# A change to a kernel

A Trainium2 kernel in raw Bass. Each change is traced through the code before it is run; then its result is given, and at the end why.

## The inputs

From the reference program:

~~~python
D_MODEL = 1024
BATCH = 1
SEQ = 256
DEPTH = 2
EXPAND = 2
D_INNER = EXPAND * D_MODEL
N_MEM = 256
EPS = 1e-6
NEG = -1e30
BIG = 1e30
POOL_WINDOWS = (2, 4, 8, 16)
POOL_WIDTH = 3 * D_INNER // 8
POOL_GROUP = POOL_WIDTH // len(POOL_WINDOWS)
RET_HEADS = 4
RET_DK = 128
RET_DV = 192
RET_CHUNK = 128
ROPE_BASE = 10000.0
MEM_HEADS = 4
MEM_DH = 128
MEM_WIDTH = MEM_HEADS * MEM_DH
NSA_HEADS = 12
NSA_KV = 2
NSA_HPG = NSA_HEADS // NSA_KV
NSA_DH = 128
CMP_BLOCK = 32
CMP_STRIDE = 16
CMP_HIDDEN = 256
SLC_BLOCK = 64
SLC_TOPK = 8
WINDOW = 512
NSA_QBLOCK = 32
REL_BUCKETS = 32
REL_MAX_DIST = 128
EVEN_SPLITS = (POOL_WIDTH, RET_HEADS * RET_DK, RET_HEADS * RET_DK, RET_HEADS * RET_DV, MEM_WIDTH, D_INNER)
ODD_SPLITS = (NSA_HEADS * NSA_DH,) + (NSA_KV * NSA_DH,) * 6 + (3 * NSA_HEADS, MEM_WIDTH, D_INNER)
EVEN_COLS = sum(EVEN_SPLITS)
ODD_COLS = sum(ODD_SPLITS)
GRID_W = 64
NA_HEADS = 8
NA_HEAD_DIM = 64
NA_WIN_ROWS = 8
NA_WIN_COLS = 16
MLA_HEADS = 8
MLA_Q_RANK = 384
def setup_inputs(seed=0):
    out = dict(first_inputs(seed))
    for name, value in second_inputs(seed + 1).items():
        if name != "x":
            out[name + "_2"] = value
    return out
def setup_inputs(seed=0):
    import zlib
    import numpy as np
    out = dict(_drawn_inputs(seed))
    spreads = {}
    factors = {'mem_norm_g': 8.0,
     'od_cmp_pe': 3.039,
     'od_cmp_b1': 8.0,
     'norm_mix_2': 7.392,
     'na_rpb_2': 6.171,
     'mla_q_norm_2': 8.0,
     'mla_kv_norm_2': 8.0,
     'norm_moe_2': 3.784,
     'norm_ple_2': 178.154,
     'norm_final_2': 181.211}
    for name, (base, spread) in spreads.items():
        noise = np.random.default_rng([zlib.crc32(name.encode()), seed]).standard_normal(out[name].shape)
        drawn = base * np.exp(spread * noise) if base else spread * noise
        out[name] = __import__('jax').numpy.asarray(drawn.astype(out[name].dtype))
    for name, factor in factors.items():
        out[name] = (out[name] * factor).astype(out[name].dtype)
    return out
~~~

## The kernel

This version passes the check below. Parts that the changes do not touch are left out, as marked.

~~~python
from contextlib import ExitStack
import numpy as np
import concourse.bass as bass
from concourse import mybir
ALU = mybir.AluOpType
ACT = mybir.ActivationFunctionType
F32 = mybir.dt.float32
AX = mybir.AxisListType.X
P = 128
T = 256
TT = T // P
D = 1024
KC = D // P
EPS = 1e-6
NEG = -1e30
RING = 12
SLOT = 2048
RH, RDK, RDV = 4, 128, 192
HALFV = RDV // 2
# ... lines 20 to 26 left out
BIASW = 384
LAYERS = 2
NAH, NAD = 8, 64
NADR, NADC = 15, 31
GRIDW = 64
# ... lines 32 to 37 stand in the diff
GROWS = GC_L + LAYERS * GL
def const_arrays():
    i = np.arange(P)
    cols = [np.eye(P, dtype=np.float32)]
    at = {"ident": (0, P)}
    def put(name, a):
        a = np.asarray(a, np.float32).reshape(P, -1)
        at[name] = (sum(c.shape[1] for c in cols), a.shape[1])
# ... lines 46 to 74 left out
    big = 16 + (np.log(np.maximum(n, 1).astype(np.float32) / 16) / np.log(128 / 16) * 16).astype(np.int32)
# ... lines 76 to 81 left out
class Steps:
    def __init__(self, eng, sem):
        self.eng, self.sem, self.base, self.n, self.saved = eng, sem, 0, 0, []
    def link(self, ins):
        self.n += 1
        ins.then_inc(self.sem, 1)
        self.eng.wait_ge(self.sem, self.base + self.n)
    def enter(self, i, stride):
        self.saved.append((self.base, self.n, stride))
        self.base, self.n = self.base + self.n + i * stride, 0
    def leave(self, trips):
        base, n, stride = self.saved.pop()
        assert self.n == stride, ("steps of a loop's body", self.n, stride)
        self.base, self.n = base, n + trips * stride
class Ring:
    def __init__(self):
        self.n, self.extra, self.saved = 0, 0, []
    def next(self):
        n = self.n
        self.n += 1
        return n % RING, n // RING + 1 + self.extra, n
    def enter(self, i, units):
        assert units % RING == 0
        self.saved.append((self.n, self.extra, units))
        self.extra = self.extra + i * (units // RING)
    def leave(self, trips):
        start, extra, units = self.saved.pop()
        assert self.n - start == units, ("units of a loop's body", self.n - start, units)
        self.n, self.extra = start + units * trips, extra
def attention(heads, fill, s="S", t="T", v="V"):
    fill = list(fill)
    take = lambda: [fill.pop(0)] if fill else []
# ... lines 114 to 159 left out
    before = len(range(b, len(FIRST_TASKS), PBANKS))
# ... lines 161 to 184 left out
MOE_UNITS = 12
PLE_UNITS = [u for e in PLE_G for u in units_of(e)]
def slots_of(units, start=0):
    at = {}
    for u in units:
        at[u] = start
# ... lines 191 to 226 left out
def build(nc, a, out, at):
    ctx = ExitStack()
    with ctx:
        def sem(name):
            return ctx.enter_context(nc.semaphore(name))
        start = (nc.sbuf_base + 31) // 32 * 32
        ring = ctx.enter_context(nc.sbuf_tensor("ring", [P, RING * SLOT], F32))
        WORDS = 28500
        big = ctx.enter_context(nc.sbuf_tensor("big", [P, WORDS], F32))
# ... lines 236 to 238 left out
        banks = [ctx.enter_context(nc.psum_tensor(f"bank{i}", [P, 512], F32)) for i in range(8)]
# ... lines 240 to 243 left out
        def take(words):
            top[0] += words
            assert top[0] <= WORDS, top[0]
            return top[0] - words
        def view(off, rows, *dims, start=0):
            n = int(np.prod(dims))
            v = big[start:start + rows, off:off + n]
            if len(dims) == 1:
                return v
            names = "abcd"[:len(dims)]
            return v.rearrange(f"p ({' '.join(names)}) -> p {' '.join(names)}",
                               **{c: d for c, d in zip(names, dims)})
# ... lines 256 to 260 left out
        uT_at = top[0]
# ... lines 262 to 267 left out
        def con(name):
            o, n = at[name]
            return big[:, con_at + o:con_at + o + n]
        ident = con("ident")
        gT_at = take(GROWS)
        gT = view(gT_at, P, GROWS)
        gl = view(take(GL), P, GL)
# ... lines 275 to 332 left out
        na_at = take(3072)
        naq, nak, nav = (view(na_at + 1024 * i, P, *d) for i, d in enumerate([(4, T), (4, T), (TT, 512)]))
        mlT = view(na_at, P, 4, T)
        B_at = take(4096)
        B = view(B_at, P, NAH, TT, T)
        KT, QT = view(B_at, MLN + MLR, MLH, T), view(B_at + 2048, MLN + MLR, MLH, T)
        F_at = take(NAH * NBIAS)
        Fb = view(F_at, P, NAH, NBIAS)
        Q = view(F_at, P, TT, MLH, MLN + MLR)
        ql, kvl = view(take(TT * QR), P, TT, QR), view(take(TT * KVR), P, TT, KVR)
        lnq, lnkv = view(take(3 * T), P, 3, T), view(G_at + 18 * T, P, 2, T)
        mlv = view(na_at + 1024, P, TT, 512)
        naT = view(take(1024), P, 4, T)
# ... lines 346 to 363 stand in the diff
        perow = view(arena + 128, 64, P)
        table = view(G_at + 8 * T, BUCKETS + 1, NH)
        hot = view(G_at + 8 * T + 16, BUCKETS + 1, 512)
        brow = view(G_at + 10 * T + 16, NH, 512)
        consts_in, mem_in, x_in, rows_in, table_in = (sem(n) for n in ("consts_in", "mem_in", "x_in", "rows_in", "table_in"))
        decay_in, biasrow_out, biasT_in, finalg_in, lastg_in = (
            sem(n) for n in ("decay_in", "biasrow_out", "biasT_in", "finalg_in", "lastg_in"))
        rpb_out, biastile_out = sem("rpb_out"), sem("biastile_out")
        side_in = sem("side_in")
        lo_ready = sem("weights_low")
        heads_low = sem("heads_low")
        uTh_ready = sem("uT_high")
        units_in = [sem(f"unit_in{s}") for s in range(RING)]
        begun = sem("weights_begun")
        rows_clear, setup_psum, setup_sb = sem("rows_clear"), sem("setup_psum"), sem("setup_sb")
        norm_ss, norm_rstd, u_ready = sem("norm_ss"), sem("norm_rstd"), sem("u_ready")
        uT_psum, uT_ready = sem("uT_psum"), sem("uT_ready")
        proj_done = sem("proj_done")
        evict = [sem(f"evicted{b}") for b in range(PBANKS)]
        tanh_ready = sem("tanh_ready")
        sc_done, negmax, exp_done, recip_done = sem("scores_done"), sem("negmax"), sem("exp_done"), sem("recip_done")
        probs_ready, pT_psum, pT_ready, pv_done, pv_read = (
            sem(n) for n in ("probs_ready", "pT_psum", "pT_ready", "pv_done", "pv_read"))
        n_sc, n_read, n_max, n_exp, n_fac, n_probs, n_tp, n_pT, n_pv, n_y = (
            sem("nsa_" + n) for n in ("scores", "scores_read", "max", "exp", "factor", "probs", "pT_psum", "pT", "pv", "y"))
        qkT_psum, qkT_ready = sem("qkT_psum"), sem("qkT_ready")
        r_sc, r_att, r_o, r_var, r_rstd, r_on, r_tp, r_y = (
            sem("ret_" + n) for n in ("scores", "att", "o", "var", "rstd", "on", "oT_psum", "y"))
        pooled_ready = sem("pooled")
        c_x, c_h, c_hs, c_hT, c_z, c_s, c_out, c_ready = (
            sem(n) for n in ("cmp_x", "cmp_hidden", "cmp_hidden_sb", "cmp_hiddenT", "cmp_z", "cmp_silu", "cmp_psum", "cmp_ready"))
        nabias, lat_ss, lat_rstd, lat_ready, krr_ready = (
            sem(n) for n in ("na_bias", "latent_ss", "latent_rstd", "latent_ready", "krope_ready"))
        gl_ready, ln_psum, ln_ready, qrope, QT_psum, QT_ready, merged = (
            sem(n) for n in ("layer_gains", "lnT_psum", "lnT_ready", "q_rope", "QT_psum", "QT_ready", "merged"))
# ... lines 399 to 408 stand in the diff
        x_ple = sem("x_embedded")
        y_out, stored = sem("y_out"), sem("stored")
        def done(eng, ins, s, n):
            ins.then_inc(s, 1)
            eng.wait_ge(s, n)
        waited = sem("waited")
        def stand(eng):
            eng.sem_inc(waited, 1)
# ... lines 417 to 419 left out
        def wait_done(eng, l, name, i):
            eng.wait_ge(proj_done, done_count(l, task_at(l, name, i)[0]))
        def wait_evicted(eng, l, name, i):
            _, b, n = task_at(l, name, i)
            eng.wait_ge(evict[b], n)
# ... lines 425 to 453 left out
        def wait_norm_src(eng, l, j):
            if l is None:
                eng.wait_ge(*[(mem_in, 16), (x_in, 16), (x_ready, 4), (x_ready, 8)][j])
                if j:
                    eng.wait_ge(uT_psum, 4 * min(j, 3))
            elif j == 0:
                eng.wait_ge(x_ple, TT + 4 * l)
# ... lines 461 to 467 stand in the diff
                "o_gate": lambda i: (P, 2 * i)}
        GATES = [t for t in FIRST_TASKS if t[0] in G_OF]
        block = ctx.enter_context(nc.Block())
        @block.sync
        def _(sp):
            sp.dma_start(memx, a["mem"][0].rearrange("(t p) d -> p t d", p=P)).then_inc(mem_in, 16)
            sp.dma_start(x, a["x"][0].rearrange("(t p) d -> p t d", p=P)).then_inc(x_in, 16)
            sp.wait_ge(rows_in, 16 * 15)
# ... lines 476 to 484 left out
            def load(src, rows, *dims, split=False):
                s, rnd, n = w.next()
                if n >= RING:
                    sp.wait_ge(begun, n - RING + 2 + (rnd - n // RING - 1) * RING)
                sp.dma_start(slot_view(s, rows, *dims), src).then_inc(units_in[s], 16)
                if split:
                    w.next()
# ... lines 492 to 495 left out
            for unit in FIRST_UNITS:
# ... lines 497 to 520 left out
                if unit == ("o_kc", 0):
                    wait_done(sp, None, "o_mv", 1)
                    g = a["final_g"]
                    sp.dma_start(finalg, bass.AP(g.tensor, 0, [[0, P], [1, D]])).then_inc(finalg_in, 16)
            def flat(m, *lead):
                return m.rearrange("l e d f -> (l e d) f") if len(m.shape) == 4 else m.rearrange("l d f -> (l d) f")
            def rows_of(m, l, n, r0, rows, c0, cols):
                return flat(m)[bass.ds(l * n + r0, rows), c0:c0 + cols]
            def tall_l(m, l, n, c0, cols, r0=0, rows=None, split=False):
# ... lines 530 to 535 stand in the diff
                    name, i = unit[0], unit[1]
                    if name == "ql":
                        tall_l(a["w_in_2"], l, D, l_off[name] + 192 * i, 192, split=True)
                    elif name == "kr":
                        tall_l(a["w_in_2"], l, D, l_off[name], MLR, split=True)
                    elif name in l_off:
                        tall_l(a["w_in_2"], l, D, l_off[name] + 256 * i, 256, split=True)
                    elif name == "wq":
                        tall_l(a["mla_wq_up_2"], l, QR, 384 * i, 384)
                    elif name == "wkv":
                        tall_l(a["mla_wkv_up_2"], l, KVR, 512 * i, 512)
                    elif name == "pw":
                        tall_l(a["ple_w_2"], l, 256, 256 * i, 256)
                    elif name in ("ya", "yb"):
# ... lines 550 to 566 stand in the diff
            sp.wait_ge(x_ready, 4 * (2 + LAYERS))
            g = a["norm_final_2"]
            sp.dma_start(lastg, bass.AP(g.tensor, 0, [[0, P], [1, D]])).then_inc(lastg_in, 16)
            sp.wait_ge(y_out, 2)
            sp.dma_start(out[0].rearrange("(t p) d -> p t d", p=P), x).then_inc(stored, 16)
            sp.wait_ge(stored, 16)
        @block.tensor
        def _(pe):
            mm = nc.tensor.matmul
            w = Ring()
            class Unit:
                before = 1
                def __init__(s, l=None, split=None):
                    s.slot, rnd, _ = w.next()
                    if split:
                        if split in HEADS:
                            pe.wait_ge(heads_low, HEADS.index(split) + 1 + l * len(HEADS))
                        else:
                            pe.wait_ge(lo_ready, split_at(l, split) + 1)
                        s.high = w.next()[0]
                    else:
                        pe.wait_ge(units_in[s.slot], 16 * rnd)
                    s.first, s.step = True, Unit.before
                    Unit.before = 2 if split else 1
                def at(s, rows, *dims):
                    v = ring[0:rows, s.slot * SLOT:s.slot * SLOT + int(np.prod(dims))]
                    return v.rearrange("p (a b) -> p a b", a=dims[0])
                def parts(s, n):
                    return [slot_words(x_, KC * n, ring_r).rearrange("p (a b) -> p a b", a=KC) for x_ in (s.slot, s.high)]
                def mark(s, ins):
                    if s.first:
                        if s.step:
                            ins.then_inc(begun, s.step)
                        s.first = False
                    return ins
            unit = [None]
            def tr(dst, src):
                rows = src.shape[0]
                return nc.tensor.transpose(dst, src, ident[0:rows, 0:rows])
# ... lines 606 to 644 left out
            def project(l, name, i):
# ... lines 646 to 654 left out
                bank, U = banks[b], unit[0]
# ... lines 656 to 669 left out
                elif name == "pool":
                    pe.wait_ge(pooled_ready, i + 1)
                    wv = U.at(HALFV, 8, 2 * HALFV)
                    ins = feat(bank, 2 * HALFV, pooled[:, 2 * i:2 * i + 2, :], 2, wv=wv[:, 2 * i:2 * i + 2, :])
                elif name == "wq":
                    wv = U.at(P, 3, 384)
# ... lines 676 to 678 left out
                elif name == "wkv":
                    wv = U.at(P, 2, 512)
                    if i % 3 < 2:
                        for hh in range(2):
                            c0 = (2 * (i % 3) + hh) * P
# ... lines 684 to 706 left out
            def scores(l, h, i, kind):
                bank = banks[3 + h % 2]
# ... lines 709 to 791 left out
            def out_proj(l, j):
# ... lines 793 to 808 left out
                for i, (_, rows) in enumerate(OUT_ROWS[j]):
# ... lines 810 to 813 left out
                    U = Unit()
# ... lines 815 to 818 left out
                    wv = U.at(rows, 2, D)
# ... lines 820 to 831 left out
            tr(banks[3][:, P:P + 64], perow).then_inc(setup_psum, 1)
            for j, plan in enumerate((EVEN, ODD)):
                kind = "eo"[j]
                P_, _ = (e_P, e_pT) if j == 0 else (o_P, o_pT)
                for entry in plan:
# ... lines 837 to 843 left out
                    elif what == "bias":
                        pe.wait_ge(table_in, 32)
                        pe.wait_ge(setup_sb, 2)
                        mm(banks[3][0:NH, :], table, hot, start=True, stop=True).then_inc(setup_psum, 1)
# ... lines 848 to 900 left out
                    elif what == "cmp":
# ... lines 902 to 904 left out
                        for kv in range(2):
                            pe.wait_ge(c_x, kv + 1)
                            for part in range(4):
                                U = Unit()
                                wv = U.at(P, KC, 256)
# ... lines 910 to 922 left out
                    elif what == "cmpO":
                        U = Unit()
                        wv = U.at(P, 4, P)
# ... lines 926 to 958 left out
            with pe.Fori(0, LAYERS) as l:
# ... lines 960 to 962 left out
                for entry in LAYER:
# ... lines 964 to 992 left out
                    elif what == "QT":
# ... lines 994 to 998 left out
                        for hh in range(2):
                            for t in range(TT):
                                ins = tr(banks[5 + h % 2][0:MLN + MLR, hh * T + t * P:hh * T + (t + 1) * P],
                                         Q[:, t, 2 * h + hh, :])
                        ins.then_inc(QT_psum, 1)
                    elif what == "pT":
                        for k in range(2):
                            for t in range(TT):
                                ins = tr(banks[3][:, k * T + t * P:k * T + (t + 1) * P], ptile[:, t, k * P:(k + 1) * P])
                        ins.then_inc(ple_pT, 1)
                    elif what == "out":
                        out_proj(l, 2)
                for entry in PLE_W[:2]:
# ... lines 1012 to 1018 stand in the diff
                                 start=k == 0, stop=k == KC - 1)
                ins.then_inc(rt_psum, 1)
                pe.wait_ge(aff_ready, l + 1)
                for t in range(TT):
                    ins = tr(banks[5][0:NE, t * P:(t + 1) * P], aff[:, t, :])
# ... lines 1024 to 1027 left out
                stand(pe)
                for t in range(TT):
                    ins = tr(banks[5][:, T + t * NE:T + (t + 1) * NE], tk[4][:, t * P:(t + 1) * P])
                ins.then_inc(rankT, 1)
                for _, name, i in PLE_W[-3:]:
# ... lines 1033 to 1083 stand in the diff
                    project(l, *entry[1:])
                w.leave(LAYERS)
        @block.scalar
        def _(act):
            A = nc.scalar.activation
            act.dma_start(big[:, con_at:con_at + ncon], a["consts"]).then_inc(consts_in, 16)
            act.wait_ge(rows_clear, 2)
            def rows(name, r0, n, off, w=P):
                src = bass.AP(a[name].tensor, off, [[w, n], [1, w]])
                act.dma_start(grow[r0:r0 + n, 0:w], src).then_inc(rows_in, 16)
            rows("mem_norm_g", GC_MEM, KC, 0)
# ... lines 1095 to 1106 left out
            def norm_in(l, j, src):
                wait_norm_src(act, l, j)
                A(u[:, 0, :], src[:, 0, :], ACT.Square, accum_out=ss[:, 0:1]).then_inc(norm_ss, 1)
                act.wait_ge(norm_rstd, norm_at(l, j) + 1)
                A(u[:, 0, :], src[:, 0, :], ACT.Copy, scale=rstd[:, 0:1]).then_inc(u_ready, 1)
            def split(l, name, i):
                unit = (name, i)
                s0, rnd, _ = slot_at(l, unit)
                s1, _, free = slot_at(l, unit, True)
                act.wait_ge(units_in[s0], 16 * rnd)
                if free is not None:
                    act.wait_ge(begun, free)
                n = words_of(name, i)
                A(slot_words(s1, n, ring_r), slot_words(s0, n), ACT.Copy).then_inc(units_in[s1], 16)
            def norm_high(l, j, gains):
                for b in (2, 3):
                    act.wait_ge(uT_psum, 4 * normT_at(l, j) + b + 1)
                    for k in (2 * b, 2 * b + 1):
                        A(uTh_r[:, k, :], banks[4 + b][:, (k % 2) * T:(k % 2 + 1) * T], ACT.Copy,
                          scale=gains[:, k:k + 1]).then_inc(uTh_ready, 1)
            def norm_out(l, j, dst, gains):
                for b in (2, 3):
                    act.wait_ge(uT_psum, 4 * normT_at(l, j) + b + 1)
                    for k in (2 * b, 2 * b + 1):
                        A(dst[:, k, :], banks[4 + b][:, (k % 2) * T:(k % 2 + 1) * T], ACT.Copy,
                          scale=gains[:, k:k + 1]).then_inc(uT_ready, 1)
            def copy(dst, src, s):
                return A(dst, src, ACT.Copy).then_inc(s, 1)
# ... lines 1135 to 1154 left out
            def evacuate(l, name, i):
                bank = bank_of(l, name, i)
                b = bank[:, :].rearrange("p (t c) -> p t c", t=2)
                if name in G_OF:
# ... lines 1159 to 1163 left out
                    A(th[0:r, gi % 2], b[0:r], ACT.Tanh, scale=0.5).then_inc(tanh_ready, 1)
# ... lines 1165 to 1207 left out
            for j, plan in enumerate((EVEN_PLAN, ODD_PLAN)):
                P_, pT_ = (e_P, e_pT) if j == 0 else (o_P, o_pT)
                for entry in plan:
# ... lines 1211 to 1253 left out
                    elif what == "cmpT":
                        act.wait_ge(c_hT, 1)
                        for n in range(4):
# ... lines 1257 to 1259 left out
                            A(ct[:, n, 0:30], cz[:, n, 0:30], ACT.Tanh, scale=0.5).then_inc(c_z, 1)
                    elif what == "cmpO":
                        act.wait_ge(c_out, 1)
                        A(kcmp[:, 0:30], banks[7][:, 0:30], ACT.Copy, scale=0.5).then_inc(c_ready, 1)
                        A(vcmp, banks[7][0:NCMP, P:3 * P].rearrange("p (g c) -> p g c", g=2), ACT.Copy,
                          scale=0.5).then_inc(c_ready, 1)
# ... lines 1266 to 1274 left out
                    elif what == "NT":
# ... lines 1276 to 1279 left out
                        copy(view(pa, P, 512), banks[5][:, :], n_pT)
                        act.wait_ge(n_tp, 2 * h + 2)
                        copy(view(pa + 512, P, 256), banks[6][:, 0:256], n_pT)
                        copy(view(pa + 768, NCMP, 256), banks[6][0:NCMP, 256:512], n_pT)
            wait_norm_src(act, None, 3)
            A(u[:, 0, :], x[:, 0, :], ACT.Square, accum_out=ss[:, 0:1]).then_inc(norm_ss, 1)
            with act.Fori(0, LAYERS) as l:
                split(l, *HEADS[0])
                norm_in(l, 0, x)
                split(l, *HEADS[1])
                act.wait_ge(rpb_out, 16 * 2 * LAYERS)
# ... lines 1291 to 1296 stand in the diff
                for entry in LAYER_PLAN:
                    what, h = entry[0], entry[1]
                    if what == "proj":
                        evacuate(l, *entry[1:])
                    elif what == "split":
# ... lines 1302 to 1307 left out
                    elif what == "QT":
                        act.wait_ge(QT_psum, 4 * l + h + 1)
                        copy(QT[:, 2 * h:2 * h + 2, :],
# ... lines 1311 to 1314 left out
                norm_out(l, 1, uT, gl[:, 8:])
                act.wait_ge(rt_max, l + 1)
                for t in range(TT):
                    A(aff[:, t, :], banks[4][:, t * NE:(t + 1) * NE], ACT.Exp, bias=rt[:, t:t + 1],
# ... lines 1319 to 1334 stand in the diff
                norm_high(l, 2, gl[:, 16:])
                for entry in PLE_PLAN:
                    if entry[0] == "split":
                        split(l, *entry[1:])
# ... lines 1339 to 1341 left out
            A(u[:, 0, :], x[:, 0, :], ACT.Square, accum_out=ss[:, 0:1]).then_inc(norm_ss, 1)
        @block.vector
        def _(dve):
            V = nc.vector
            steps = Steps(dve, v_step)
            def norm_stats(l, j, src):
                wait_norm_src(dve, l, j)
                V.tensor_tensor_reduce(out=u[:, 1, :], in0=src[:, 1, :], in1=src[:, 1, :], scale=1.0, scalar=0.0,
                                       op0=ALU.mult, op1=ALU.add, accum_out=ss[:, 1:2]).then_inc(norm_ss, 1)
# ... lines 1351 to 1380 left out
            def split(l, name, i):
                s0, _, _ = slot_at(l, (name, i))
                s1, rnd, _ = slot_at(l, (name, i), True)
                dve.wait_ge(units_in[s1], 16 * rnd)
# ... lines 1385 to 1393 left out
            def rope_half(o1, o2, x1, x2, cos, sin, signal):
# ... lines 1395 to 1400 left out
                V.tensor_tensor(o2, t4[2], t4[3], ALU.add).then_inc(signal, 1)
# ... lines 1402 to 1405 left out
            def evacuate_task(l, name, i):
                bank = bank_of(l, name, i)
# ... lines 1408 to 1441 left out
                elif name in ("ya", "yb"):
# ... lines 1443 to 1448 left out
                    if name == "yb":
                        wait_evicted(dve, l, "yb", i)
                        V.tensor_tensor(G[:, 2 * i:2 * i + 2, :], G[:, 2 * i:2 * i + 2, :], g, ALU.add).then_inc(merged, 1)
# ... lines 1452 to 1462 left out
                elif name == "pg":
# ... lines 1464 to 1468 left out
                    V.scalar_tensor_tensor(out=x[:, :, cols], in0=th[:, i % 2], scalar=0.5, in1=x[:, :, cols],
                                           op0=ALU.mult, op1=ALU.add).then_inc(x_ple, 1)
# ... lines 1471 to 1479 left out
            def add_out(l, j):
                for c in range(4):
                    dve.wait_ge(wout_done, 4 * out_at(l, j) + c + 1)
                    xs = x[:, c // 2, (c % 2) * 512:(c % 2 + 1) * 512]
# ... lines 1484 to 1486 left out
            for j, plan in enumerate((EVEN_PLAN, ODD_PLAN_V)):
                for entry in plan:
# ... lines 1489 to 1573 left out
                    elif what == "NS":
# ... lines 1575 to 1587 left out
                        V.scalar_tensor_tensor(
                            out=cs_, in0=banks[3][:, T:T + 2 * NCMP].rearrange("p (b c) -> p b c", b=2),
                            scalar=P ** -0.5, in1=strided(b0 + P + CB - 1, P, (-P, 2), (CS, NCMP)),
                            op0=ALU.mult, op1=ALU.add).then_inc(n_read, 1)
# ... lines 1592 to 1611 left out
            with dve.Fori(0, LAYERS) as l:
# ... lines 1613 to 1616 left out
                for entry in LAYER_PLAN:
# ... lines 1618 to 1664 left out
                    elif what == "LN":
                        half = lambda b: b.rearrange("p (k c) -> p k c", k=2)
                        gb_ = lambda c, n: gl[:, c:c + n].unsqueeze(2).broadcast_to([P, n, T])
                        dve.wait_ge(ln_psum, 3 * l + 1)
                        V.tensor_tensor(lnkv, half(banks[4][:, :]), gb_(27, 2), ALU.mult).then_inc(ln_ready, 1)
                        dve.wait_ge(ln_psum, 3 * l + 2)
                        V.tensor_tensor(lnq[:, 0:2, :], half(banks[5][:, :]), gb_(24, 2), ALU.mult).then_inc(ln_ready, 1)
# ... lines 1672 to 1674 left out
                        V.tensor_copy(KT[MLN:MLN + MLR], banks[6][0:MLR, T:2 * T].unsqueeze(1)
                                      .broadcast_to([MLR, MLH, T])).then_inc(ln_ready, 1)
# ... lines 1677 to 1690 left out
                V.tensor_tensor(aff, aff, rt[:, 4:6].unsqueeze(2).broadcast_to([P, TT, NE]), ALU.mult).then_inc(aff_ready, 1)
# ... lines 1692 to 1694 left out
                steps.link(V.tensor_copy(tk[0], banks[5][0:NE, 0:T]))
                for r in range(CAP // 8):
                    src, dst = tk[r % 2], tk[(r + 1) % 2]
                    stand(dve)
                    steps.link(V.max(m8, src))
                    stand(dve)
                    steps.link(V.match_replace(dst, m8, src, -1.0))
                steps.link(V.tensor_scalar(tk[2], tk[0], 0.0, None, ALU.is_lt))
                steps.link(V.tensor_tensor_scan(tk[3], con("ones")[0:NE], tk[2], 0.0, ALU.mult, ALU.add))
                done(dve, V.tensor_tensor(tk[4], tk[3], tk[2], ALU.mult), rank, l + 1)
                dve.wait_ge(rankT, l + 1)
# ... lines 1706 to 1735 stand in the diff
                    if entry[0] == "split":
                        split(l, *entry[1:])
                    else:
                        evacuate(l, *entry[1:])
                steps.leave(LAYERS)
# ... lines 1741 to 1743 left out
        def _(pool):
# ... lines 1745 to 1757 left out
            def split(l, name, i):
                s0, _, _ = slot_at(l, (name, i))
                s1, rnd, _ = slot_at(l, (name, i), True)
                pool.wait_ge(units_in[s1], 16 * rnd)
# ... lines 1762 to 1768 left out
            for j, plan in enumerate((EVEN, ODD)):
                for entry in plan:
# ... lines 1771 to 1795 left out
                    elif what == "NT":
# ... lines 1797 to 1799 left out
                        for t in range(TT):
                            s_ = strided(base + t * S_W, P, (T, 2), (1, P * (t + 1)))
                            g.tensor_tensor(s_, s_, fac[:, t, 1:3].unsqueeze(2).broadcast_to([P, 2, P * (t + 1)]), ALU.mult)
                        s_ = strided(base + 2 * T, P, (S_W, 2), (1, NCMP))
                        g.tensor_tensor(s_, s_, fac[:, :, 0].unsqueeze(2).broadcast_to([P, 2, NCMP]),
                                        ALU.mult).then_inc(n_probs, 1)
            norm(None, 3)
            with pool.Fori(0, LAYERS) as l:
                steps.enter(l, POOL_LAYER)
# ... lines 1809 to 1815 stand in the diff
                        strided(F_at + h * NBIAS + 2 * NADC, P, (-2 * NADC, TT), (NADC, 4), (1, GRIDW)),
                        con("namask").unsqueeze(1).unsqueeze(1).broadcast_to([P, TT, 4, GRIDW]),
                        ALU.add).then_inc(nabias, 1)
                for entry in LAYER:
                    what, h = entry[0], entry[1]
                    if what == "T":
                        normalise(h, att_at(l, h), b_S)
                    elif what == "latent":
                        pool.wait_ge(lat_ss, l + 1)
                        for n, wd in enumerate((QR, KVR)):
                            stand(pool)
                            steps.link(g.tensor_scalar(lms[:, 2 * n:2 * n + 2], lss[:, 2 * n:2 * n + 2], 1.0 / wd, EPS,
                                                       ALU.mult, ALU.add))
                        g.tensor_tensor(lrstd, lms, neghalf[:, 0:4], ALU.pow).then_inc(lat_rstd, 1)
# ... lines 1830 to 1841 stand in the diff
                steps.leave(LAYERS)
            norm(LAYERS, 0)
STEPS_LAYER, POOL_LAYER = 71, 5
_INS = ["x", "mem", "norm_g", "final_g", "mem_norm_g", "rel_bias", "ev_w_in", "ev_pool_w", "ev_pool_scale",
        "ev_w_mem_kv", "ev_w_out", "od_w_in", "od_cmp_pe", "od_cmp_w1", "od_cmp_b1", "od_cmp_w2", "od_w_mem_kv",
        "od_w_out", "p_2", "norm_mix_2", "w_in_2", "na_rpb_2", "mla_q_norm_2", "mla_wq_up_2", "mla_kv_norm_2",
        "mla_wkv_up_2", "w_na_o_2", "w_mla_o_2", "w_out_2", "norm_moe_2", "w_router_2", "moe_w1_2", "moe_w3_2",
        "moe_w2_2", "norm_ple_2", "ple_gate_w_2", "ple_w_2", "norm_final_2"]
def kernel(**inputs):
# ... lines 1851 to 1853 left out
    consts, at, decay, hot = const_arrays()
# ... lines 1855 to 1862 left out
~~~

## The check

Each version is built for the chip and then run in the instruction-level simulator with its race detector on. The run must end, and the outputs must be finite and agree with the reference within bounds. A version can fail by a data race, a semaphore race, a deadlock, NaN or inf, wrong values, a read of memory that it has not written, or a refusal by the build. The simulator fills memory that was never written with NaN and refuses most reads of bytes that still belong to an earlier tile. The race detector takes semaphore waits and drains, with what follows from them, as order. Queue order serves between TensorE's matmuls and transposes, except in the row-tile case below; on another engine it does not order a compute instruction's write after an earlier compute instruction's read, whatever the distance. It also counts as data races, when nothing orders them, two engines on one PSUM bank and 32-partition quadrant, reads included; two matmuls from different row tiles of one tiling mode into one bank and quadrant; and two Pool instructions in which different Q7 cores both read or both write the same 16 partitions, the cores being counted from each operand's start partition. A wait on an engine's compute instruction covers its earlier compute instructions. Most reads of SBUF or PSUM bytes last written under another tensor's name are refused, padding included.

## Change 1, to the kernel above

~~~diff
--- before.py
+++ after.py
@@ -32,6 +32,7 @@
 MLH, MLN, MLR, MLV = 8, 64, 32, 64
 QR, KVR = 384, 256
 NE, CAP = 16, 32
+BATCH = 4
 NBIAS = 5 * NADC + GRIDW
 GC_MEM, GC_EVEN, GC_ODD, GC_POOL, GC_B1, GC_L = 0, 8, 16, 24, 32, 36
 GL = 29
@@ -346,18 +347,20 @@
         krr, krb = view(take(64), P, TT, MLR), view(take(64), P, TT, MLR)
         rp_at = take(4 * 128)
         rw = view(take(128), P, KC, NE)
+        gm = view(take(KC), P, KC)
         ptile = view(G_at + 16 * T, P, TT, T)
         b_S, b_pT = view(u_at, P, 2, TT, T), view(u_at + 1024, P, 2, TT, T)
-        xg = view(na_at, P, KC, CAP)
-        comb = view(na_at + 256, P, T)
-        prep = view(na_at + 512, P, TT, 4, CAP)
-        onehot = view(na_at + 768, P, TT, CAP)
-        mth, ma, mb, hT = (view(na_at + 832 + 256 * i, P, 256) for i in range(4))
-        ob = view(na_at + 1856, P, D)
-        aff, affh, idxT = (view(na_at + 2880 + 32 * i, P, TT, NE) for i in range(3))
-        rt = view(na_at + 3010, P, 12)
-        tk = [view(B_at + 256 * i, NE, T) for i in range(5)]
-        m8 = view(B_at + 1280, NE, 8)
+        xg = view(na_at, P, KC, BATCH, CAP)
+        comb = view(na_at + 1024, P, T)
+        prep = view(na_at + 1280, P, TT, 4, CAP)
+        onehot = view(na_at + 1536, P, TT, BATCH, CAP)
+        mth, ma, mb, hT = (view(na_at + 1792 + 256 * i, P, 256) for i in range(4))
+        aff, affh, idxT = (view(na_at + 2816 + 32 * i, P, TT, NE) for i in range(3))
+        rt = view(na_at + 2912, P, 12)
+        ob = view(B_at, P, 512)
+        tk_at = uT_at + KC * T
+        tk = [view(tk_at + 256 * i, NE, T) for i in range(5)]
+        m8 = view(tk_at + 1280, NE, 8)
         pwb = view(B_at + 2048, P, TT, D)
         pT = view(B_at + 1536, P, TT, T)
         grow = view(arena, P, P)
@@ -399,10 +402,10 @@
         wout_done, x_ready = sem("wout_done"), sem("x_ready")
         rt_psum, rt_max, rt_exp, aff_ready, rtT, rank, rankT, idx_ready = (
             sem("route_" + n) for n in ("logits", "max", "exp", "aff", "affT", "rank", "rankT", "idx"))
-        slots_ready, gathered, xg_ready, comb_ready, up_done, th_ready, act_ready, hT_psum, hT_ready, down_done, \
-            ob_ready, scattered, x_acc = (sem("moe_" + n) for n in (
-                "slots", "gathered", "xg", "combine", "up", "tanh", "act", "hT_psum", "hT", "down", "out",
-                "scattered", "x"))
+        slots_ready, gathered, xg_ready, comb_psum, comb_ready, up_done, th_ready, act_ready, hT_psum, hT_ready, \
+            down_done, ob_ready, scattered, x_acc = (sem("moe_" + n) for n in (
+                "slots", "gathered", "xg", "combine_psum", "combine", "up", "tanh", "act", "hT_psum", "hT", "down",
+                "out", "scattered", "x"))
         ple_pT, ple_pTs = sem("ple_pT_psum"), sem("ple_pT")
         v_step, s_step, g_step = sem("vector_step"), sem("scalar_step"), sem("pool_step")
         onehot_ready = sem("moe_onehot")
@@ -461,7 +464,7 @@
             elif j == 1:
                 eng.wait_ge(x_ready, 4 * (3 + l))
             else:
-                eng.wait_ge(x_acc, 4 * NE * (l + 1))
+                eng.wait_ge(x_acc, 4 * (l + 1))
             if l is not None:
                 eng.wait_ge(gl_ready, l + 1 if l is not LAYERS else LAYERS)
         G_OF = {"e_gate": lambda i: (HALFV, 2 * i) if i < 8 else (P, 16 + 2 * (i - 8)),
@@ -530,6 +533,11 @@
                 rows = rows or n
                 load(rows_of(m, l, n, r0, rows, c0, cols).rearrange("(k p) c -> p k c", p=P), P, rows // P, cols,
                      split=split)
+            def pairs(m, row):
+                s, rnd, n = w.next()
+                sp.wait_ge(begun, n - RING + 2 + (rnd - n // RING - 1) * RING)
+                src = flat(m)[bass.ds(row, 2 * P), :].rearrange("(p r) c -> p (r c)", r=2)
+                sp.dma_start(ring[:, s * SLOT:(s + 1) * SLOT], src).then_inc(units_in[s], 16)
             with sp.Fori(0, LAYERS) as l:
                 w.enter(l, PER_LAYER)
                 for unit in LAYER_UNITS:
@@ -550,17 +558,13 @@
                         tall_l(a["w_na_o_2"] if name == "ya" else a["w_mla_o_2"], l, 512, 512 * i, 512)
                     else:
                         tall_l(a["w_out_2"], l, D, 0, D, OUT_ROWS[2][unit[2]][0], 256)
-                with sp.Fori(0, NE) as e:
-                    w.enter(e, MOE_UNITS)
-                    le = l * NE + e
-                    for m in ("moe_w1_2", "moe_w3_2"):
-                        for i in range(4):
-                            tall_l(a[m], le, D, 0, D, 256 * i, 256)
-                    for half in range(2):
-                        for fb in range(2):
-                            src = flat(a["moe_w2_2"])[bass.ds(le * D, D), half * 512:(half + 1) * 512]
-                            load(src.rearrange("(j b p) c -> b p j c", b=2, p=P)[fb], P, 4, 512)
-                    w.leave(NE)
+                with sp.Fori(0, NE // BATCH) as b:
+                    w.enter(b, BATCH * MOE_UNITS)
+                    for q in range(BATCH):
+                        for m in ("moe_w1_2", "moe_w3_2", "moe_w2_2"):
+                            for i in range(4):
+                                pairs(a[m], (l * NE + q) * D + b * (BATCH * D) + 256 * i)
+                    w.leave(NE // BATCH)
                 for name, i in PLE_UNITS:
                     tall_l(a["ple_gate_w_2"], l, D, 256 * i, 256, split=True)
                 w.leave(LAYERS)
@@ -1012,7 +1016,7 @@
                     project(l, *entry[1:])
                 norm_T(l, 1)
                 wait_uT(l, 1)
-                pe.wait_ge(side_in, 48 * (l + 1))
+                pe.wait_ge(side_in, 64 * (l + 1))
                 for t in range(TT):
                     for k in range(KC):
                         ins = mm(banks[4][:, t * NE:(t + 1) * NE], uT[:, k, t * P:(t + 1) * P], rw[:, k, :],
@@ -1033,51 +1037,60 @@
                     wait_evicted(pe, l, name, i)
                 pe.wait_ge(idx_ready, l + 1)
                 stand(pe)
-                with pe.Fori(0, NE) as e:
-                    w.enter(e, MOE_UNITS)
-                    m = l * NE + e
-                    pe.wait_ge(slots_ready, m + 1)
+                for bank in banks[0:4]:
+                    mm(bank[:, 0:2], ident[0:64, :], ident[0:64, 64:66], start=True, stop=True)
+                with pe.Fori(0, NE // BATCH) as b:
+                    w.enter(b, BATCH * MOE_UNITS)
+                    g4 = l * (NE // BATCH) + b
+                    pe.wait_ge(onehot_ready, g4 + 1)
                     for k in range(KC):
+                        c0 = 256 * (k // 2) + k % 2
                         for t in range(TT):
-                            ins = mm(banks[4][:, k * CAP:(k + 1) * CAP], u[:, t, k * P:(k + 1) * P], onehot[:, t, :],
-                                     start=t == 0, stop=t == TT - 1)
-                    ins.then_inc(gathered, 1)
-                    for t in range(TT):
-                        ins = tr(banks[7][:, T + t * P:T + (t + 1) * P], prep[:, t].rearrange("p j s -> p (j s)"))
-                    ins.then_inc(gathered, 1)
-                    pe.wait_ge(xg_ready, m + 1)
-                    for up in range(2):
-                        for part in range(4):
+                            ins = mm(banks[4 + 2 * (k // 4)][:, (k % 4) * P:(k % 4 + 1) * P], u[:, t, c0:c0 + 255:2],
+                                     onehot[:, t].rearrange("p q s -> p (q s)"), start=t == 0, stop=t == TT - 1)
+                        if k % 4 == 3:
+                            ins.then_inc(gathered, 1)
+                    for q in range(BATCH):
+                        m = l * NE + b * BATCH + q
+                        for up in range(2):
+                            for part in range(4):
+                                if q == 0 and up == 0 and part % 2 == 0:
+                                    pe.wait_ge(xg_ready, 2 * g4 + part // 2 + 1)
+                                U = Unit()
+                                wv = U.at(P, 2, D)
+                                for r in range(2):
+                                    k = 2 * part + r
+                                    for j in range(4):
+                                        ins = mm(banks[5 + up][32 * j:32 * j + 32, 0:256], xg[:, k, q, :],
+                                                 wv[:, r, 256 * j:256 * (j + 1)], start=k == 0, stop=k == KC - 1)
+                                        U.mark(ins)
+                            ins.then_inc(up_done, 1)
+                        pe.wait_ge(slots_ready, m + 1)
+                        for t in range(TT):
+                            ins = tr(banks[7][:, T + t * P:T + (t + 1) * P], prep[:, t].rearrange("p j s -> p (j s)"))
+                        ins.then_inc(comb_psum, 1)
+                        pe.wait_ge(act_ready, m + 1)
+                        pe.wait_ge(comb_ready, m + 1)
+                        for r in range(2):
+                            ins = tr(banks[7][:, r * P:(r + 1) * P], mb[:, r * P:(r + 1) * P])
+                        ins.then_inc(hT_psum, 1)
+                        pe.wait_ge(hT_ready, m + 1)
+                        for j in range(4):
                             U = Unit()
                             wv = U.at(P, 2, D)
-                            for kk in range(2):
-                                k = 2 * part + kk
-                                for j in range(4):
-                                    ins = mm(banks[5 + up][32 * j:32 * j + 32, 0:256], xg[:, k, :],
-                                             wv[:, kk, 256 * j:256 * (j + 1)], start=k == 0, stop=k == KC - 1)
-                                    U.mark(ins)
-                        ins.then_inc(up_done, 1)
-                    pe.wait_ge(act_ready, m + 1)
-                    pe.wait_ge(comb_ready, m + 1)
-                    for fb in range(2):
-                        ins = tr(banks[7][:, fb * P:(fb + 1) * P], mb[:, fb * P:(fb + 1) * P])
-                    ins.then_inc(hT_psum, 1)
-                    pe.wait_ge(hT_ready, m + 1)
-                    for half in range(2):
-                        for fb in range(2):
-                            U = Unit()
-                            wv = U.at(P, 4, 512)
-                            for j in range(4):
-                                ins = U.mark(mm(banks[5 + half][32 * j:32 * j + 32, :],
-                                                hT[:, fb * P + 32 * j:fb * P + 32 * j + 32], wv[:, j, :],
-                                                start=fb == 0, stop=fb == 1))
+                            for half in range(2):
+                                for r in range(2):
+                                    c = 32 * (2 * half + r)
+                                    ins = U.mark(mm(banks[4][c:c + 32, :], hT[:, r * P + 32 * j:r * P + 32 * j + 32],
+                                                    wv[:, r, half * 512:(half + 1) * 512], start=j == 0, stop=j == 3))
                         ins.then_inc(down_done, 1)
-                    pe.wait_ge(ob_ready, 2 * (m + 1))
-                    for half in range(2):
+                        pe.wait_ge(ob_ready, m + 1)
                         for t in range(TT):
-                            mm(banks[2 * t + half][:, :], comb[:, t * P:(t + 1) * P], ob[:, half * 512:(half + 1) * 512],
-                               start=True, stop=True).then_inc(scattered, 1)
-                    w.leave(NE)
+                            for half in range(2):
+                                mm(banks[2 * t + half][:, :], comb[64 * half:64 * half + 64, t * P:(t + 1) * P],
+                                   ob[64 * half:64 * half + 64, :], start=False, stop=True,
+                                   skip_group_check=True).then_inc(scattered, 1)
+                    w.leave(NE // BATCH)
                 norm_T(l, 2)
                 wait_uT(l, 2)
                 for entry in PLE_G:
@@ -1291,6 +1304,8 @@
                 act.dma_start(Fb, rpb_rows.rearrange("l p h n -> (l p) h n")[bass.ds(l * P, P)]).then_inc(side_in, 16)
                 act.dma_start(rw, a["w_router_2"].rearrange("l d e -> (l d) e")[bass.ds(l * D, D), :]
                               .rearrange("(k p) e -> p k e", p=P)).then_inc(side_in, 16)
+                act.dma_start(gm.rearrange("p (i r) -> p i r", r=2), a["norm_moe_2"].rearrange("l d -> (l d)")
+                              [bass.ds(l * D, D)].rearrange("(i p r) -> p i r", p=P, r=2)).then_inc(side_in, 16)
                 act.dma_start(ptile, a["p_2"].rearrange("l o t c -> (l o t) c")[bass.ds(l * T, T), :]
                               .rearrange("(k p) c -> p k c", p=P)).then_inc(side_in, 16)
                 norm_high(l, 0, gl)
@@ -1319,16 +1334,17 @@
                       accum_out=rt[:, 2 + t:3 + t]).then_inc(rt_exp, 1)
                 for entry in PLE_W[2:]:
                     evacuate(l, *entry[1:])
-                with act.Fori(0, NE) as e:
-                    m = l * NE + e
-                    act.wait_ge(gathered, 2 * m + 2)
-                    copy(comb, banks[7][:, T:2 * T], comb_ready)
-                    act.wait_ge(up_done, 2 * m + 1)
-                    A(mth, banks[5][:, 0:256], ACT.Tanh, scale=0.5).then_inc(th_ready, 1)
-                    act.wait_ge(hT_psum, m + 1)
-                    copy(hT, banks[7][:, 0:256], hT_ready)
-                    act.wait_ge(down_done, 2 * m + 1)
-                    copy(ob[:, 0:512], banks[5][:, :], ob_ready)
+                with act.Fori(0, NE // BATCH) as b:
+                    for q in range(BATCH):
+                        m = l * NE + b * BATCH + q
+                        act.wait_ge(up_done, 2 * m + 1)
+                        A(mth, banks[5][:, 0:256], ACT.Tanh, scale=0.5).then_inc(th_ready, 1)
+                        act.wait_ge(comb_psum, m + 1)
+                        copy(comb, banks[7][:, T:2 * T], comb_ready)
+                        act.wait_ge(hT_psum, m + 1)
+                        copy(hT, banks[7][:, 0:256], hT_ready)
+                        act.wait_ge(down_done, m + 1)
+                        copy(ob, banks[4][:, :], ob_ready)
                 split(l, *HEADS[2])
                 norm_in(l, 2, x)
                 split(l, *HEADS[3])
@@ -1706,30 +1722,37 @@
                 V.tensor_copy(idxT, banks[5][:, T:T + TT * NE].rearrange("p (t e) -> p t e", t=TT)).then_inc(idx_ready, 1)
                 dve.wait_ge(idx_ready, l + 1)
                 stand(dve)
-                with dve.Fori(0, NE) as e:
-                    m = l * NE + e
-                    steps.enter(e, 1)
-                    V.tensor_tensor(onehot, con("iota").unsqueeze(1).broadcast_to([P, TT, CAP]),
-                                    idxT[:, :, bass.ds(e, 1)].broadcast_to([P, TT, CAP]),
-                                    ALU.is_equal).then_inc(onehot_ready, 1)
-                    dve.wait_ge(gathered, 2 * m + 1)
-                    V.tensor_tensor(xg, banks[4][:, 0:T].rearrange("p (k s) -> p k s", k=KC),
-                                    gl[:, 8:16].unsqueeze(2).broadcast_to([P, KC, CAP]), ALU.mult).then_inc(xg_ready, 1)
-                    dve.wait_ge(xg_ready, m + 1)
-                    dve.wait_ge(th_ready, m + 1)
-                    steps.link(V.scalar_tensor_tensor(out=ma, in0=mth, scalar=1.0, in1=banks[5][:, 0:256],
-                                                      op0=ALU.add, op1=ALU.mult))
-                    dve.wait_ge(up_done, 2 * m + 2)
-                    done(dve, V.tensor_tensor(mb, ma, banks[6][:, 0:256], ALU.mult), act_ready, m + 1)
-                    dve.wait_ge(down_done, 2 * m + 2)
-                    V.tensor_copy(ob[:, 512:1024], banks[6][:, :]).then_inc(ob_ready, 1)
+                with dve.Fori(0, NE // BATCH) as b:
+                    g4 = l * (NE // BATCH) + b
+                    steps.enter(b, BATCH)
+                    V.tensor_tensor(onehot, con("iota").unsqueeze(1).unsqueeze(1).broadcast_to([P, TT, BATCH, CAP]),
+                                    idxT[:, :, bass.ds(b * BATCH, BATCH)].unsqueeze(3)
+                                    .broadcast_to([P, TT, BATCH, CAP]), ALU.is_equal).then_inc(onehot_ready, 1)
+                    for n in range(2):
+                        dve.wait_ge(gathered, 2 * g4 + n + 1)
+                        V.tensor_tensor(xg[:, 4 * n:4 * n + 4].rearrange("p k q s -> p k (q s)"),
+                                        banks[4 + 2 * n][:, :].rearrange("p (k s) -> p k s", k=4),
+                                        gm[:, 4 * n:4 * n + 4].unsqueeze(2).broadcast_to([P, 4, BATCH * CAP]),
+                                        ALU.mult).then_inc(xg_ready, 1)
+                    for q in range(BATCH):
+                        m = l * NE + b * BATCH + q
+                        dve.wait_ge(th_ready, m + 1)
+                        steps.link(V.scalar_tensor_tensor(out=ma, in0=mth, scalar=1.0, in1=banks[5][:, 0:256],
+                                                          op0=ALU.add, op1=ALU.mult))
+                        dve.wait_ge(up_done, 2 * m + 2)
+                        done(dve, V.tensor_tensor(mb.rearrange("p (r c) -> p c r", r=2),
+                                                  ma.rearrange("p (c r) -> p c r", r=2),
+                                                  banks[6][:, 0:256].rearrange("p (c r) -> p c r", r=2), ALU.mult),
+                             act_ready, m + 1)
+                        if q == BATCH - 1:
+                            dve.wait_ge(comb_psum, m + 1)
+                    steps.leave(NE // BATCH)
+                for t in range(TT):
                     for half in range(2):
-                        for t in range(TT):
-                            dve.wait_ge(scattered, 4 * m + 2 * half + t + 1)
-                            xs = x[:, t, half * 512:(half + 1) * 512]
-                            V.tensor_tensor(xs, banks[2 * t + half][:, :], xs, ALU.add).then_inc(x_acc, 1)
-                            dve.wait_ge(x_acc, 4 * m + 2 * half + t + 1)
-                    steps.leave(NE)
+                        dve.wait_ge(scattered, 4 * NE * (l + 1) - 3 + 2 * t + half)
+                        xs = x[:, t, half * 512:(half + 1) * 512]
+                        V.tensor_tensor(xs, banks[2 * t + half][:, :], xs, ALU.add).then_inc(x_acc, 1)
+                dve.wait_ge(x_acc, 4 * (l + 1))
                 norm_rows(l, 2, x)
                 norm_parts(l, 2, gl[:, 16:])
                 for entry in PLE_PLAN:
@@ -1809,7 +1832,7 @@
                 norm(l, 0)
                 for unit in HEADS[:2]:
                     split(l, *unit)
-                pool.wait_ge(side_in, 48 * (l + 1))
+                pool.wait_ge(side_in, 64 * (l + 1))
                 for h in range(NAH):
                     g.tensor_tensor(
                         strided(B_at + h * TT * T, P, (T, TT), (GRIDW, 4), (1, GRIDW)),
@@ -1830,12 +1853,16 @@
                 norm(l, 1)
                 pool.wait_ge(idx_ready, l + 1)
                 stand(pool)
-                with pool.Fori(0, NE) as e:
-                    m = l * NE + e
-                    pool.wait_ge(onehot_ready, m + 1)
-                    g.tensor_tensor(prep, onehot.unsqueeze(2).broadcast_to([P, TT, 4, CAP]),
-                                    affh[:, :, bass.ds(e, 1)].unsqueeze(3).broadcast_to([P, TT, 4, CAP]),
-                                    ALU.mult).then_inc(slots_ready, 1)
+                with pool.Fori(0, NE // BATCH) as b:
+                    for q in range(BATCH):
+                        m = l * NE + b * BATCH + q
+                        if q == 0:
+                            pool.wait_ge(onehot_ready, l * (NE // BATCH) + b + 1)
+                        else:
+                            pool.wait_ge(comb_psum, m)
+                        g.tensor_tensor(prep, onehot[:, :, q, :].unsqueeze(2).broadcast_to([P, TT, 4, CAP]),
+                                        affh[:, :, bass.ds(b * BATCH + q, 1)].unsqueeze(3)
+                                        .broadcast_to([P, TT, 4, CAP]), ALU.mult).then_inc(slots_ready, 1)
                 norm(l, 2)
                 for unit in HEADS[2:]:
                     split(l, *unit)
~~~

### Trace

**Step 1. Hunks in order.**
- `BATCH = 4` is added.
- Views: `gm` takes 8 words. `xg`, `comb`, `prep`, `onehot`, `mth`.., `aff`.. and `rt` are relaid in `na_at`. `ob` goes to `B_at` with 512 words. `tk` and `m8` go to `uT_at + KC * T`.
- Semaphores: `comb_psum` is new.
- `wait_norm_src`: `x_acc` is counted per layer (4).
- sync: `pairs` loads 2 rows per partition, and a 4-trip loop replaces the 16-trip one.
- tensor: `side_in` becomes 64. There are zero matmuls on banks 0..3, gathers into banks 4 and 6, down into bank 4, and scatter accumulating in banks 0..3.
- scalar: a `gm` DMA, and a new expert loop.
- vector: batched `onehot` and `xg`, permuted `mb`, and one final add into `x`.
- pool: `side_in` becomes 64, and `prep` is made per expert.

**Step 2. Layout.** `xg` is 8·4·32 = 1024 words (0..1024), `comb` 1024..1280, `prep` 1280..1536 and `onehot` 2·4·32 = 256 to 1792. The four 256-word views end at 2816, the three 32-word ones at 2912, and `rt` at 2924, below 3072. There is no overlap. `ob` covers `B_at`..+512, clear of `pT` (+1536) and `pwb` (+2048). `tk` needs 1288 words after `uT`. Lines 262 to 267 are left out; the name `uTh_r` and the 2048-word size suggest the high half of `uT`. Norm 1 writes only `uT` on ACT (`norm_out(l, 1, uT, ...)`), and `norm_high(l, 2)` comes after the experts, so no printed access collides. The total of `take` cannot be formed; growth is 8 words.

**Step 3. Weight order.** `pairs` uses row `(l * NE + q) * D + b * (BATCH * D) + 256 * i`. For b=1, q=2 that is expert 6. Partition p holds rows 2p and 2p+1 of the 256-row block, and 2·1024 = 2048 words fill a slot. Units per expert are w1 ×4, w3 ×4, w2 ×4; PE makes 2·4 + 4 `Unit()`s in that order. `w.enter(b, 48)`: 48 is a multiple of 12, and 4 trips give 192, as 16·12 did. The `begun` wait is the formula of `load`; each unit's first matmul is marked, so it covers the earlier unit's reads.

**Step 4. Do the feature permutations agree?** Gather k reads `u[:, t, c0:c0 + 255:2]`. k=0 gives 0,2,..,254; k=7 has c0=769 and ends at 1023. Row p of chunk k is therefore feature 256(k//2)+2p+k%2. The up matmul has k = 2·part+r with `wv[:, r]` = row 256·part+2p+r, which is equal. `gm[p, 2i+r]` comes from `"(i p r) -> p i r"`, equal again. For down, `mb[p, r·128+c] = ma[p, 2c+r]`. After transposing, hT row c, column r·128+32j+s is feature 256j+2c+r, and the w2 unit j holds row 256j+2p+r. All match.

**Step 5. Down and scatter values.** Partitions c = 32(2·half+r) of bank 4 hold the partial sum over j for that r. `comb` holds four copies of the 32 slots, so a K=64 product over rows 64·half..+64 adds r=0 and r=1 and weights both alike. The result lands in bank 2t+half, which is right.

**Step 6. Does `start=False` begin on stale bits?** `ident[0:64, 64:66]` is all zeros, so each init matmul writes zeros in columns 0:2 on all 128 partitions and clears the bank's bits first. The Trainium skill's PSUM page says a write without the start flag overwrites where the bit is clear and adds where it is set. Columns 0:2 add to 0 and the rest overwrite once. No other matmul in the loop uses banks 0..3. The init lies after `wait_evicted` of the last three `PLE_W` tasks and after `idx_ready`.

**Step 7. Row tiles.** Init uses rows 0-63; banks 1 and 3 are later fed from rows 64-127. Are these ordered? After the init come gathers that increment `gathered`, DVE raises `xg_ready`, and PE waits on it. A wait covers earlier instructions, so the pair is ordered. Afterwards each bank is fed by one row tile only. `scattered` counts both tiles; the TensorE page states that matmuls complete in program order, so 4·NE·(l+1)−3+2t+half names bank 2t+half's last write.

**Step 8. PSUM banks.** First trip: bank 4 was last read for the router exponentials, before `aff_ready`. DVE reads bank 4 after gathered 1 while PE fills bank 6. Up 0 writes bank 5. Up 1 writes bank 6 only after `xg_ready` 2. Bank 5 for the next expert follows `act_ready`, after ACT's tanh and DVE's reads. In bank 7, `comb_ready` precedes the hT transposes, and `hT_ready` precedes down and the next comb transposes. Bank 4: `ob_ready` precedes the next down or gather. No pair is open.

**Step 9. SBUF reuse.** `prep` for q>0 waits `comb_psum` ≥ m, the previous transpose. For q=0 it waits `onehot_ready`, which DVE raises after `comb_psum` of the last expert; that wait also closes Pool's read of `onehot` before its overwrite. `xg` is rewritten after the new gather, which is later on PE than all ups. `ob` and `comb` are rewritten after PE increments that follow the old scatter. `mth` follows `up_done`, behind `act_ready`. `ma` lies behind `steps.link` and `done`; `mb` is rewritten behind `up_done`, which is later on PE than the old hT transposes. In the next layer the `gm` DMA follows ACT's `x_acc` wait in `norm_in(l, 2)`, after DVE's reads.

**Step 10. Counts.** `side_in` has four DMAs, 64 per layer, and both printed waits are 64·(l+1). The `pT` transposes print no wait; the left-out `LAYER` lines decide that. `steps.enter(b, 4)` sees four links, 16 per layer as before, so 71 stands. `x_acc` is 4 per layer in both the writer and `wait_norm_src`. `ob_ready` and `down_done` are now one per expert on all sides.

**Step 11. Cycles and operands.** In one expert: ups → tanh → ma/mb → `act_ready`; prep → `comb_psum` → `comb_ready`; hT; down; `ob_ready`; scatter. ACT takes tanh, comb, hT, ob in that same order. DVE's last `comb_psum` wait needs only Pool and PE. There is no cycle. The new tensor_tensor patterns have three free dims; each has at most one PSUM input, and Pool has none.

**Step 12. Weighing.** No fault was found. The riskiest new access is the accumulation into banks 0..3 across sixteen experts, closed by `mm(bank[:, 0:2], ident[0:64, :], ident[0:64, 64:66], start=True, stop=True)` and by the `xg_ready` wait. The unseen residue is the words behind `uT` and any hidden wait on `side_in`. The forecast is a pass.

Verdict before the run: it passes the check (chance of passing: 83 in 100).

### Result

The version passed the check. It also gave the right result on a Trainium2 chip.

## Why change 1 passed

A near version failed with a data race:

~~~text
RaceCondition: Single-core race (core 0)
WRITE(big) without proper synchronization with prior op READ(big) which is PE instruction #4538, but this WRITE is only synchronized with PE instructions through #4537.
Prior Instruction I-6237 :  PE Matmult wait:S[moe_slots]>=R[PE_tmp_6234] out=[dt.float32@bank7_set+256:[[512, 128], [1, 128]]] in=[dt.float32@big_set+8192:[[28500, 128], [1, 128]], dt.float32@big_set+16772:[[28500, 128], [1, 128]]] start_tensor_calc=True stop_tensor_calc=True is_transpose=True tile_size=(128, 128) tile_position=(0, 0) 
[cut]
~~~

From that version to this one:

~~~diff
--- before.py
+++ after.py
@@ -1746,5 +1746,5 @@
                              act_ready, m + 1)
                         if q == BATCH - 1:
-                            dve.wait_ge(slots_ready, m + 1)
+                            dve.wait_ge(comb_psum, m + 1)
                     steps.leave(NE // BATCH)
                 for t in range(TT):
~~~

The tightest reuse is `prep`, a single buffer that Pool rewrites for every expert. For q>0 Pool waits `pool.wait_ge(comb_psum, m)`, so the previous expert's transposes have read it. For q=0 Pool waits only on `onehot_ready`, so the order must come through DVE. The line `dve.wait_ge(comb_psum, m + 1)` at q == BATCH - 1 supplies it: DVE writes the next `onehot` only after PE has transposed the last expert's `prep`. PE had itself waited `slots_ready`, so the same wait also covers Pool's read of the old `onehot`.

The near version waited `slots_ready` there. That shows Pool finished writing `prep`, not that PE read it. DVE's latest PE knowledge was then `up_done`. The message fits: the read is a transpose waiting on `moe_slots` into `bank7_set+256`, the t=0 comb transpose, and the write is ordered only through #4537, likely the last up matmul. The writer is cut; it is likely Pool's q=0 `prep`.

The rule, that another engine's write needs a wait covering the earlier read, comes from the check's text and the message. The accumulation in banks 0..3 is sound by the PSUM page: the zero matmuls clear the bits once, later `start=False` writes overwrite or add. The chip result was reported separately.

The trace in hindsight. The forecast was right. Step 9 decided it: `onehot_ready`, raised "after `comb_psum` of the last expert", orders the q=0 `prep` write. Step 12 ranked the bank 0..3 accumulation as riskiest instead; the near run shows how thin the `prep` chain is.

Step 11's "needs only Pool and PE" holds: before that wait DVE has waited `up_done` of the q=3 expert, so PE is already past the q=2 `ob_ready` wait and the up weights. Step 11 is false in "patterns have three free dims": that holds for `onehot` and `prep`, but the `xg` and `mb` operations have two and the final add one.

Step 2's words behind `uT`, step 8's last reader of bank 4 and step 10's hidden `pT` wait rested on left-out lines; the pass found no fault there.

To carry over. When experts are batched and one staging buffer is still rewritten per expert, check that the batch's first rewrite is ordered after the last reader of the previous batch, through a wait that covers that read (on the reader's own increment or on that of a later compute instruction of its engine, say) and not only through one that its producer raises before the read.
